# A change to a kernel

A Trainium2 kernel in raw Bass. Each change is traced through the code before it is run; then its result is given, and at the end why.

## The inputs

From the reference program:

~~~python
D_MODEL = 1024
BATCH = 1
SEQ = 256
DEPTH = 1
N_MOD = 6
EPS = 1e-6
GM_CHUNK = 128
GM_HEAD = 128
GM_GROUPS = D_MODEL // GM_HEAD
GM_WIDTH = GM_GROUPS * GM_HEAD
SSM_INNER = 2 * D_MODEL
SSM_HEAD_DIM = 64
SSM_HEADS = SSM_INNER // SSM_HEAD_DIM
SSM_GROUPS = 8
SSM_STATE = 128
SSM_CONV = 4
SSM_CHUNK = 128
CONV_DIM = SSM_INNER + 2 * SSM_GROUPS * SSM_STATE
D_FF = 4 * D_MODEL
IN_SIZES = (GM_WIDTH, GM_WIDTH, SSM_INNER, CONV_DIM, SSM_HEADS, D_MODEL, D_MODEL)
IN_WIDTH = sum(IN_SIZES)
MOBA_HEAD_DIM = 64
MOBA_HEADS = (D_MODEL // 2) // MOBA_HEAD_DIM
MOBA_WIDTH = MOBA_HEADS * MOBA_HEAD_DIM
MOBA_BLOCK = 256
MOBA_TOPK = 3
Q_BLOCK = 128
GLA_HEADS = 4
GLA_VAL_DIM = (D_MODEL // 2) // GLA_HEADS
GLA_KEY_DIM = GLA_VAL_DIM // 2
GLA_VWIDTH = GLA_HEADS * GLA_VAL_DIM
GLA_KWIDTH = GLA_HEADS * GLA_KEY_DIM
GLA_GATE_RANK = 16
GLA_GATE_TAU = 16.0
GLA_CHUNK = 64
MIX_WIDTH = MOBA_WIDTH + GLA_VWIDTH
D_FF_2 = 256 * ((8 * D_MODEL // 3 + 255) // 256)
CONV_WIDTH = 3
def setup_inputs(seed=0):
    out = dict(first_inputs(seed))
    for name, value in second_inputs(seed + 1).items():
        if name != "x":
            out[name + "_2"] = value
    return out
def setup_inputs(seed=0):
    import zlib
    import numpy as np
    out = dict(_drawn_inputs(seed))
    spreads = {}
    factors = {'gm_norm_w': 8.0,
     'gm_bs': 3.605,
     'conv_b': 8.0,
     'd_skip': 5.008,
     'ssm_norm_w': 4.883,
     'attn_norm_g_2': 3.033,
     'b_gate_2': 2.853,
     'gla_norm_g_2': 6.55,
     'ffn_norm_g_2': 3.97,
     'conv_b_2': 4.075,
     'final_norm_g_2': 2.848}
    for name, (base, spread) in spreads.items():
        noise = np.random.default_rng([zlib.crc32(name.encode()), seed]).standard_normal(out[name].shape)
        drawn = base * np.exp(spread * noise) if base else spread * noise
        out[name] = jnp.asarray(drawn.astype(out[name].dtype))
    for name, factor in factors.items():
        out[name] = (out[name] * factor).astype(out[name].dtype)
    return out
~~~

## The kernel

This version passes the check below. Parts that the changes do not touch are left out, as marked.

~~~python
from contextlib import ExitStack, contextmanager
import concourse.bass as bass
from concourse import mybir
ALU = mybir.AluOpType
ACT = mybir.ActivationFunctionType
AX_X = mybir.AxisListType.X
F32 = mybir.dt.float32
F32R = mybir.dt.float32r
U32 = mybir.dt.uint32
P = 128
T = 256
TT = T // P
D = 1024
KT = D // P
EPS = 1e-6
NT = 4
SLOTS = 4
# ... lines 18 to 21 left out
FF_TILES = 32
GLU_TILES = 22
# ... lines 24 to 34 left out
STAGES = [("v", 2, 1), ("u", 2, 1), ("xbc", 8, 1), ("zg", 8, 1), ("gm", 2, 1), ("ssm", 2, 2), ("out", 2, 1),
          ("ff1", 8, 1), ("ff2", 2, 4), ("in2", 6, 1), ("out2", 2, 1), ("up", 11, 1), ("down", 2, 3)]
GROUP, _g = {}, 0
for _name, _c, _n in STAGES:
    GROUP[_name] = _g
    _g += _c * _n
MOD_PAIRS_FIRST = 2
N_MOD_FIRST = MOD_PAIRS_FIRST * KT
N_RAW = _g + 8
EVAC_XBC, EVAC_ZG, EVAC_FF1, EVAC_IN2, EVAC_UP = 4, 12, 20, 27, 33
RES_OUT, RES_FF2, RES_OUT2, RES_DOWN = 0, 8, 16, 24
N_READY = 7
UNITS = 6
SCORE_BANK = [0, 2, 3, 0, 2, 0]
# ... lines 49 to 54 stand in the diff
        return g
    if g <= GROUP["gm"]:
        return GROUP["zg"] + 2 * (g - GROUP["zg"]) - 1
    return 8 + g
class Steps:
    def __init__(self, eng, sem):
        self.eng, self.sem, self.base, self.n = eng, sem, 0, 0
    def __call__(self, ins):
        self.n += 1
        ins.then_inc(self.sem, 1)
        self.eng.wait_ge(self.sem, self.base + self.n)
# ... lines 66 to 72 left out
        self.base, self.n = 0, start + trips * per
# ... lines 74 to 78 left out
def two_blocks(nc, panels, x_t, cols_d, square_d, ws_t, bs_rows, wdt_d, wglr_d, wgu_d, rope_d, levels_d, neg_d, out):
    with ExitStack() as ctx:
        def at(name, kb, shape, dt=F32):
            return nc.alloc_sbuf_tensor_at(name, [P] + shape, dt, offset=16896 + int(kb * 1024))
        def sem(name):
            return ctx.enter_context(nc.semaphore(name))
        raw = at("raw", 0, [SLOTS, 1024])
        w_hi = at("w_hi", 16, [SLOTS, 1024], F32R)
        w_lo = at("w_lo", 32, [SLOTS, 1024], F32R)
        mod_first = at("mod_first", 72, [N_MOD_FIRST, 1024])
        xres = at("xres", 48, [KT, T])
        act_hi = at("act_hi", 56, [KT, T], F32R)
        act_lo = at("act_lo", 64, [KT, T], F32R)
# ... lines 92 to 103 left out
        conv_acc = at("conv_acc", 152, [2, NT, T])
# ... lines 105 to 111 left out
        xdt = at("xdt", 168, [2, T])
        c_in = at("c_in", 172, [HPG, P])
        state = at("state", 174, [T])
        xw = at("xw", 175, [T])
        b_tok = at("b_tok", 201, [P])
        cbm = at("cbm", 201.5, [2, P])
        tmp_a = at("tmp_a", 160, [KT, T])
# ... lines 119 to 124 stand in the diff
        k_sb = at("k_sb", 76, [4, T])
        mv_sb = at("mv_sb", 80, [TT, 512])
        gqk = at("gqk", 84, [4, T])
        gv_sb = at("gv_sb", 88, [TT, 512])
        gr_sb = at("gr_sb", 92, [4, T])
# ... lines 130 to 137 left out
        rope_c = at("rope_c", 127, [2, NT, T])
        q_rot = at("q_rot", 164, [NT, T])
        k_rot = at("k_rot", 168, [NT, T])
        og_stat = at("og_stat", 200.5, [2, GLA_HEADS * TT])
        mix_hi = at("mix_hi", 136, [KT, T], F32R)
        mix_lo = at("mix_lo", 144, [KT, T], F32R)
        prob = at("prob", 152, [6, 512])
        rr_sb = at("rr_sb", 152, [T])
        r1_sb = at("r1_sb", 135, [T])
        pre2_hi = at("pre2_hi", 136, [KT, T], F32R)
        pre2_lo = at("pre2_lo", 144, [KT, T], F32R)
# ... lines 149 to 154 stand in the diff
        fconv_acc = at("fconv_acc", 125, [2, NT, T])
        glu_sb = at("glu_sb", 133, [2, 2, T])
        cols = at("cols", 176, [NCOLS])
        square = at("square", 178.25, [4, P])
        ones = at("ones", 180.25, [P])
# ... lines 160 to 162 left out
        modc = at("modc", 182.25, [48])
# ... lines 164 to 187 left out
        upto, after, ident = (square[:, i, :] for i in range(3))
        proj_ps = ctx.enter_context(nc.psum_tensor("proj_ps", [P, 2, NT * T], F32))
        aux = ctx.enter_context(nc.psum_tensor("aux", [P, 4, 512], F32))
        landed = [sem(f"landed_{s}") for s in range(SLOTS)]
# ... lines 192 to 194 left out
        taken = sem("taken")
        used = sem("used")
        evac_act = sem("evac_act")
# ... lines 198 to 219 left out
        S = {n: sem(n) for line in names.values() for n in line.split()}
# ... lines 221 to 226 left out
        def _(sp):
            sp.dma_start(cols[:], cols_d).then_inc(S["cols_in"], 16)
            sp.dma_start(wdt[:], wdt_d).then_inc(S["wdt_in"], 16)
            for j in range(2):
                sp.dma_start(xres[:, 4 * j:4 * j + 4, :], x_t[:, 4 * j:4 * j + 4, :]).then_inc(x_in[j], 16)
            def load_mod(half, rs):
                for r in rs:
                    for a in range(2):
                        dst = mod_first[:, half * KT + 2 * r:half * KT + 2 * r + 2, 512 * a:512 * a + 512]
                        sp.dma_start(dst, panels[(2 * a + half) * SLOTS + r].rearrange("p (k n) -> p k n", k=2)
                                     ).then_inc(mod_in[half * (KT // 2) + r], 16)
            def free(rg, s):
                sp.wait_ge(taken, rg * SLOTS + (s + 1 - SLOTS))
            def load(rg, s):
                free(rg, s)
                sp.dma_start(raw[:, s, :], panels[bass.ds(rg * SLOTS + (N_MOD_FIRST + s), 1)].rearrange("a p n -> p (a n)")
                             ).then_inc(landed[s], 16)
            def load_mod_pair(rg, first, par, s):
# ... lines 245 to 247 left out
                sp.dma_start(raw[:, s, :].rearrange("p (a n) -> p a n", a=2), pair.rearrange("a p n -> p a n")
                             ).then_inc(landed[s], 16)
            def load_first(n):
                if n >= SLOTS:
                    free(n // SLOTS, n % SLOTS)
                sp.dma_start(raw[:, n % SLOTS, :], panels[N_MOD_FIRST + FIRST_ORDER[n]]).then_inc(landed[n % SLOTS], 16)
# ... lines 254 to 262 left out
            first_mod = GROUP["zg"] + 2
            with sp.Fori(2 * N_HALF // SLOTS, first_mod - 1) as i:
                for s in range(SLOTS):
                    load(i, s)
            with sp.Fori(0, 4) as i:
                for par in range(2):
                    for s in range(SLOTS):
# ... lines 270 to 278 stand in the diff
            sp.wait_ge(S["stored"], 4 * 16)
        def need(eng, s, value):
            if not isinstance(value, int) or value > 0:
                eng.wait_ge(s, value)
# ... lines 283 to 287 left out
        def _(pool):
            step = Steps(pool, S["pool_step"])
            pool.wait_ge(landed[3], 16)
            pool.dma_start(square[:], square_d).then_inc(S["early_in"], 16)
            pool.wait_ge(landed[3], 2 * 16)
            for dst, src in ((wst, ws_t), (bs_sb, bs_rows)):
                pool.dma_start(dst[:], src).then_inc(S["sgu_in"], 16)
# ... lines 295 to 298 left out
            def ssd_side(g, par, first=False):
# ... lines 300 to 308 left out
                if not first:
                    pool.wait_ge(S["g2_ok"], g)
                    nc.gpsimd.tensor_tensor(out=g_sq[:, 0], in0=g_sq[:, 0], in1=g_sq[:, 1], op=ALU.add).then_inc(S["gsq_ok"], 1)
# ... lines 312 to 329 left out
            def sum_squares(n, weighted=False):
                for sq, done, summed in ((tmp_b, "sq_done", "sq_sum"), (tmp_a, "sqw_done", "sqw_sum"))[:1 + weighted]:
                    pool.wait_ge(S[done], (KT * n if sq is tmp_b else 0) + 4)
                    step(nc.gpsimd.tensor_tensor(out=sq[:, 0:2], in0=sq[:, 0:2], in1=sq[:, 2:4], op=ALU.add))
                    nc.gpsimd.tensor_tensor(out=sq[:, 0], in0=sq[:, 0], in1=sq[:, 1], op=ALU.add).then_inc(S[summed], 1)
# ... lines 335 to 337 left out
            pool.wait_ge(used, (GROUP["ff2"] + 8) * SLOTS)
# ... lines 339 to 353 left out
        def _(act):
            def split_hi(g, s, rg=None):
                rg = landed_group(g) if rg is None else rg
                act.wait_ge(landed[s], rg * 16 + 16)
                need(act, used, g * SLOTS + (s + 1 - SLOTS))
                nc.scalar.copy(w_hi[:, s, :], raw[:, s, :]).then_inc(hi_done, 1)
            def split_all(g, rg=None):
                for s in range(SLOTS):
                    split_hi(g, s, rg)
            def evac(dst, g, par, func=ACT.Copy):
                act.wait_ge(used, g * SLOTS + SLOTS)
                if not isinstance(g, int):
                    settle(act)
                src = proj_ps[:, par].rearrange("p (n t) -> p n t", n=dst.shape[1])
                if func == ACT.Copy:
                    return nc.scalar.copy(dst, src).then_inc(evac_act, 1)
                return nc.scalar.activation(dst, src, func).then_inc(evac_act, 1)
            def squares(ks, res=None, weight=None):
                for k in ks:
                    if res is None:
                        act.wait_ge(x_in[k // 4], 16)
                    else:
                        act.wait_ge(S["res_ok"], res + k + 1)
                    nc.scalar.activation(tmp_b[:, k], xres[:, k], ACT.Square).then_inc(S["sq_done"], 1)
                    if weight:
                        nc.scalar.activation(tmp_a[:, k], xres[:, k], ACT.Square, scale=weight(k)).then_inc(S["sqw_done"], 1)
            def unscaled_hi(ks, dst, res, scale):
                for k in ks:
                    act.wait_ge(S["res_ok"], res + k + 1)
                    nc.scalar.activation(dst[:, k], xres[:, k], ACT.Identity, bias=zero8[:, 0:1], scale=scale(k)).then_inc(S["pre_hi"], 1)
# ... lines 384 to 393 left out
            def norm_hi(a, shift, beside, ks=range(KT)):
                for k in ks:
                    act.wait_ge(S["nrm_t"], KT * a + k + 1)
                    nc.scalar.activation(act_hi[:, k], tmp_a[:, k], ACT.Identity, bias=shift(k)).then_inc(S["nrm_hi"], 1)
# ... lines 398 to 416 left out
            def evac_v(j):
                act.wait_ge(used, N_HALF + 2 * j + 2)
                nc.scalar.activation(v_sb[:, :, 512 * j:512 * j + 512], proj_ps[:, j].rearrange("p (n t) -> p n t", n=TT),
                                     ACT.Gelu_apprx_tanh).then_inc(evac_act, 1)
# ... lines 421 to 425 left out
            act.wait_ge(evac_act, 2)
# ... lines 427 to 433 left out
            act.wait_ge(used, 2 * N_HALF)
            nc.scalar.activation(u_sb[:, 0:4], aux[:, 2:4].rearrange("p a (n t) -> p (a n) t", n=2), ACT.Gelu_apprx_tanh
                                 ).then_inc(evac_act, 1)
# ... lines 437 to 450 left out
            def conv_silu(c):
                act.wait_ge(S["conv_done"], NT * (c + 1))
                nc.scalar.activation(xbc[:, NT * c:NT * c + NT], conv_acc[:, c % 2], ACT.Silu).then_inc(S["xbc_done"], 1)
            def last_tap(c, acc, w, b, done, src=None):
                for nt in range(NT):
# ... lines 456 to 458 left out
                    if nt % 2:
                        ins.then_inc(evac_act if nt == NT - 1 else done, 1)
            for c in range(8):
# ... lines 462 to 466 left out
                act.wait_ge(used, (GROUP["xbc"] + c) * SLOTS + SLOTS)
# ... lines 468 to 536 left out
            for dst, src in ((rope_sb, rope_d), (level_sb, levels_d), (neg_sb, neg_d), (wgu, wgu_d), (wglr, wglr_d)):
                act.dma_start(dst[:], src).then_inc(S["late_in"], 16)
# ... lines 539 to 553 left out
            for j in range(2):
# ... lines 555 to 558 left out
                nc.scalar.copy(act_hi[:, 4 * j:4 * j + 4], zg[:, 16 + 4 * j:20 + 4 * j]).then_inc(S["mix_h"], 1)
# ... lines 560 to 568 left out
            def ff1_step(c, par):
# ... lines 570 to 573 left out
                nc.scalar.copy(ff_hi[:, bass.ds(c * NT, NT), :], sq_sb[:, par].rearrange("p (n t) -> p n t", n=NT)
                               ).then_inc(S["ffhi_ok"], 1)
            with act.Fori(0, 4) as i:
                ff1_step(i * 2, 0)
                ff1_step(i * 2 + 1, 1)
            final_w = lambda k: col("final_norm_w", k)
            for g in range(4):
                split_all(GROUP["ff2"] + g + 1)
            scale2 = lambda k: small[:, 88 + k:89 + k]
            act.wait_ge(S["late_in"], 80)
            nc.scalar.copy(wglr_hi[:], wglr[:]).then_inc(S["narrow_hi_ok"], 1)
            unscaled_hi(range(4), pre2_hi, RES_FF2, scale2)
# ... lines 586 to 599 stand in the diff
            root(3, stat[:, 3])
            split_hi(i2 + 1, 0)
            row_scale(2, rr_sb[:])
            norm_hi(2, lambda k: zero8[:, k:k + 1], lambda k: split_hi(i2 + 1, (k + 1) // 2) if k in (1, 3, 5) else None)
            def level_exp(e):
# ... lines 605 to 620 left out
            def turn_part(n, x, par, w):
# ... lines 622 to 626 left out
                if n == 3:
                    ins.then_inc(evac_act, 1)
# ... lines 629 to 650 left out
            def moba_high(half):
                act.wait_ge(S["ym_mm"], half + 1)
                nc.scalar.copy(flat(mix_hi[:, 4 + 2 * half:6 + 2 * half]), aux[:, 2 + half]).then_inc(S["ym_h"], 1)
# ... lines 654 to 668 left out
            nc.scalar.activation(og_stat[:, 0], proj_ps[:, 0, 0:GLA_HEADS * TT], ACT.Sqrt, bias=eps[:]).then_inc(S["og_rt"], 1)
# ... lines 670 to 708 left out
            def gate_silu(c):
                act.wait_ge(S["fc_done"], NT * (c + 1))
                nc.scalar.activation(fconv_acc[:, c % 2, 0:2], fconv_acc[:, c % 2, 0:2], ACT.Silu).then_inc(S["fc_silu"], 1)
            def glu_high(c):
                act.wait_ge(S["glu_f"], c + 1)
                nc.scalar.copy(glu_hi[:, 2 * c:2 * c + 2], glu_sb[:, c % 2]).then_inc(S["glu_h"], 1)
# ... lines 715 to 718 left out
            act.wait_ge(used, (up + 2) * SLOTS)
# ... lines 720 to 725 left out
            for c in range(2, 12):
# ... lines 727 to 732 left out
                if c < 11:
                    act.wait_ge(used, (up + c) * SLOTS + SLOTS)
# ... lines 735 to 744 left out
        def _(dve):
            step = Steps(dve, S["dve_step"])
            tt, ts, stt = nc.vector.tensor_tensor, nc.vector.tensor_scalar, nc.vector.scalar_tensor_tensor
            def split_lo(g, s):
                dve.wait_ge(hi_done, g * SLOTS + (s + 1))
                tt(out=w_lo[:, s, :], in0=raw[:, s, :], in1=w_hi[:, s, :].bitcast(F32), op=ALU.subtract).then_inc(taken, 1)
            def split_all(g):
                for s in range(SLOTS):
                    split_lo(g, s)
            def mod_panel(src, k, done, count, first=0):
                c_k = silu_c[:, k:k + 1]
                if k == first:
                    ts(out=mod_acc[:], in0=src, scalar1=c_k, scalar2=0.0, op0=ALU.mult, op1=ALU.add).then_inc(done, 1)
                else:
                    stt(out=mod_acc[:], in0=src, scalar=c_k, in1=mod_acc[:], op0=ALU.mult, op1=ALU.add).then_inc(done, 1)
# ... lines 760 to 766 left out
            def mod_raw_panel(rg, s, k):
                dve.wait_ge(landed[s], rg * 16 + 16)
                mod_panel(raw[:, s], k, taken, rg * SLOTS + (s + 1))
            def mod_first_evac(half):
                dve.wait_ge(S["mod_mm"], half + 1)
                part = lambda ap: ap.rearrange("p (a n) -> p a n", a=2)[:, :, 4 * half:4 * half + 4]
                tt(out=part(modc[:, 0:16]), in0=part(aux[:, 1, 0:16]), in1=part(col("b_mod", 0, 16)),
                   op=ALU.add).then_inc(S["mod_done"], 1)
                dve.wait_ge(S["mod_done"], half + 1)
            def mod_evac(pair):
                dve.wait_ge(S["mod_mm"], pair + (MOD_PAIRS_FIRST + 1))
                tt(out=modc[:, bass.ds(pair * 8 + 16, 8)], in0=aux[:, 3, 0:8], in1=cols[:, bass.ds(pair * 8 + (COL["b_mod"] + 16), 8)],
                   op=ALU.add).then_inc(S["mod_done"], 1)
# ... lines 780 to 782 left out
            def broadcast(n, src, wait=True):
                tt(out=diag[:], in0=spread(ident, 1, TT), in1=spread(src, 2, P), op=ALU.mult).then_inc(S["rs_done"], 1)
# ... lines 785 to 787 left out
            def norm_apply(a, scale, shift, beside, ks=range(KT), rs=rs_ps):
                for pair in ks[::2]:
# ... lines 790 to 792 left out
                    for k in (pair, pair + 1):
                        dve.wait_ge(S["nrm_hi"], KT * a + k + 1)
                        dve.wait_ge(S["nrm_t"], KT * a + k + 1)
                        stt(out=act_lo[:, k], in0=tmp_a[:, k], scalar=shift(k), in1=act_hi[:, k].bitcast(F32),
                            op0=ALU.add, op1=ALU.subtract).then_inc(S["nrm_lo"], 1)
# ... lines 798 to 800 left out
            def unscaled_lo(ks, hi, lo, scale, count):
                for n, k in enumerate(ks):
                    dve.wait_ge(S["pre_hi"], count + k + 1)
                    stt(out=lo[:, k], in0=xres[:, k], scalar=scale(k), in1=hi[:, k].bitcast(F32), op0=ALU.mult,
                        op1=ALU.subtract).then_inc(S["pre_lo"], 1)
            def softplus_lost(e, u, small_part):
                step(stt(out=small_part, in0=u, scalar=1.0, in1=e, op0=ALU.subtract, op1=ALU.subtract))
            def softplus_add(inverse_u, ln, small_part):
                step(stt(out=small_part, in0=small_part, scalar=-1.0, in1=inverse_u, op0=ALU.mult, op1=ALU.mult))
                step(tt(out=ln, in0=ln, in1=small_part, op=ALU.add))
            def add_residual(par, nts, gate=None, j=None):
                for nt in nts:
                    k = 4 * (par if j is None else j) + nt
                    src = proj_ps[:, par, nt * T:nt * T + T]
                    if gate is None:
                        last = tt(out=xres[:, k], in0=xres[:, k], in1=src, op=ALU.add)
                    else:
# ... lines 818 to 823 stand in the diff
            nc.vector.memset(avg_v[:], 1.0 / P).then_inc(S["ready"], 1)
            nc.vector.memset(eps[:], EPS).then_inc(S["ready"], 1)
            nc.vector.memset(warm[:], 0.0).then_inc(S["ready"], 1)
            nc.vector.memset(zero8[:], 0.0).then_inc(S["ready"], 1)
            for n, (name, credit) in enumerate((("seg_mm", 2), ("cum_mm", 1), ("ecum_ok", 1),
# ... lines 829 to 832 left out
            for k in (8, 32):
                step(ts(out=col("b_mod", k, 8), in0=col("b_mod", k, 8), scalar1=1.0, scalar2=None, op0=ALU.add))
# ... lines 835 to 871 left out
            stt(out=dts[:, 4], in0=dts[:, 3], scalar=-1.0, in1=dts[:, 3], op0=ALU.mult, op1=ALU.max).then_inc(S["dt_abs"], 1)
            split_lo(3, 2)
            dve.wait_ge(S["dt_exp"], 1)
            ts(out=dts[:, 6], in0=dts[:, 5], scalar1=1.0, scalar2=None, op0=ALU.add).then_inc(S["dt_u"], 1)
# ... lines 876 to 896 left out
            dve.wait_ge(evac_act, EVAC_XBC)
# ... lines 898 to 906 left out
            def earlier_taps(c, pair, acc, taps, w, first_tap, last_evac, tap_sem, done, src=None):
                tiles = (2 * pair, 2 * pair + 1)
                behind = (c * NT + 2 * pair) * (taps - 2)
                for n, back in enumerate(range(1, taps)):
                    for nt in tiles:
# ... lines 912 to 914 left out
                        elif n == 0:
                            dve.wait_ge(evac_act, last_evac + c + 1)
# ... lines 917 to 973 left out
            def branch_gm(j):
                dve.wait_ge(S["sig_ok"], 1)
                dve.wait_ge(used, (GROUP["gm"] + j + 1) * SLOTS)
                tt(out=zg[:, 16 + 4 * j:20 + 4 * j], in0=zg[:, 16 + 4 * j:20 + 4 * j],
                   in1=proj_ps[:, j].rearrange("p (n t) -> p n t", n=NT), op=ALU.mult).then_inc(evac_dve, 1)
# ... lines 979 to 1001 left out
            for j in range(2):
# ... lines 1003 to 1008 left out
                dve.wait_ge(used, (GROUP["ssm"] + 2 * j + 2) * SLOTS)
                tt(out=gb, in0=gb, in1=proj_ps[:, j].rearrange("p (n t) -> p n t", n=NT), op=ALU.mult).then_inc(evac_dve, 1)
                dve.wait_ge(evac_dve, 3 + j)
                tt(out=ga, in0=ga, in1=gb, op=ALU.add).then_inc(S["mix_f"], 1)
# ... lines 1013 to 1018 left out
            dve.wait_ge(used, (GROUP["out"] + 1) * SLOTS)
            add_residual(0, range(NT), 16)
            dve.wait_ge(S["bank_done"], 1)
# ... lines 1022 to 1024 left out
            dve.wait_ge(used, (GROUP["out"] + 2) * SLOTS)
            add_residual(1, (2, 3), 16)
            split_lo(GROUP["ff1"], 2)
            dve.wait_ge(S["res_ok"], RES_OUT + KT)
            inverse(1, stat[:, 1])
            broadcast(1, stat[:, 1])
            norm_apply(1, lambda k: modc[:, 32 + k:33 + k], lambda k: modc[:, 24 + k:25 + k], ahead(GROUP["ff1"]))
            def ff1_step(c, par):
                split_all(c + (GROUP["ff1"] + 1))
                dve.wait_ge(evac_act, c + (EVAC_FF1 + 1))
                tt(out=sq_sb[:, par], in0=relu_sb[:, par], in1=relu_sb[:, par], op=ALU.mult).then_inc(S["sq_ok"], 1)
                dve.wait_ge(S["ffhi_ok"], c + 1)
                tt(out=ff_lo[:, bass.ds(c * NT, NT), :], in0=sq_sb[:, par].rearrange("p (n t) -> p n t", n=NT),
                   in1=ff_hi[:, bass.ds(c * NT, NT), :].bitcast(F32), op=ALU.subtract).then_inc(S["ff_ok"], 1)
            with dve.Fori(0, 4) as i:
                ff1_step(i * 2, 0)
                ff1_step(i * 2 + 1, 1)
# ... lines 1042 to 1049 stand in the diff
            dve.wait_ge(S["narrow_hi_ok"], 2)
# ... lines 1051 to 1066 stand in the diff
            step(tt(out=stat[:, 3], in0=stat[:, 2], in1=aux[:, 2, TT:2 * TT], op=ALU.mult))
            tt(out=stat[:, 3], in0=stat[:, 3], in1=stat[:, 2], op=ALU.mult).then_inc(S["ratio_ok"], 1)
            inverse(3, stat[:, 1])
            step(tt(out=stat[:, 1], in0=stat[:, 1], in1=stat[:, 2], op=ALU.mult))
            broadcast(2, stat[:, 1], wait=False)
# ... lines 1072 to 1090 left out
            stt(out=gt[:, 0], in0=og[:, 0:2], scalar=-1.0, in1=og[:, 0:2], op0=ALU.mult, op1=ALU.max).then_inc(S["gx_abs"], 1)
            dve.wait_ge(used, (i2 + 1) * SLOTS)
# ... lines 1093 to 1097 left out
            ts(out=gt[:, 2], in0=gt[:, 1], scalar1=1.0, scalar2=None, op0=ALU.add).then_inc(S["gx_u"], 1)
# ... lines 1099 to 1118 left out
            def level_pick(l):
                dve.wait_ge(S["lev_mm"], l + 1)
                bank = 2 * (l % 2)
# ... lines 1122 to 1133 left out
            def rope_cos(w):
                dve.wait_ge(used, (i2 + 2 + w) * SLOTS)
                tt(out=rope_c[:, w], in0=proj_ps[:, 1 - w].rearrange("p (n t) -> p n t", n=NT), in1=spread(rope_sb[:, 0], 1, NT),
                   op=ALU.mult).then_inc(S["cos_ok"], 1)
            def rope_sin(w, x_rot):
                dve.wait_ge(evac_act, EVAC_IN2 + 2 + w)
                step(tt(out=x_rot[:], in0=x_rot[:], in1=spread(rope_sb[:, 1], 1, NT), op=ALU.mult))
            def rope_sum(w, x, x_rot):
                dve.wait_ge(S["cos_ok"], w + 1)
                tt(out=x[:], in0=rope_c[:, w], in1=x_rot[:], op=ALU.add).then_inc(S["rope_ok"], 1)
# ... lines 1144 to 1181 left out
            def moba_low(half):
                dve.wait_ge(S["ym_h"], half + 1)
                tiles = slice(4 + 2 * half, 6 + 2 * half)
# ... lines 1185 to 1229 left out
            dve.wait_ge(used, GROUP["out2"] * SLOTS + 6)
# ... lines 1231 to 1234 left out
            dve.wait_ge(S["bank_done"], 3)
            add_residual(1, (0, 1))
            lo3((2, 3))
            dve.wait_ge(used, GROUP["out2"] * SLOTS + 8)
# ... lines 1239 to 1243 left out
            dve.wait_ge(S["res_ok"], RES_OUT2 + KT)
# ... lines 1245 to 1250 left out
            dve.wait_ge(used, (up + 1) * SLOTS)
# ... lines 1252 to 1257 left out
            def glu_low(c):
                dve.wait_ge(S["glu_h"], c + 1)
                part = slice(2 * c, 2 * c + 2)
                tt(out=glu_lo[:, part, :], in0=glu_sb[:, c % 2], in1=glu_hi[:, part, :].bitcast(F32),
                   op=ALU.subtract).then_inc(S["glu_ok"], 1)
# ... lines 1263 to 1277 left out
            for c in range(2, 12):
                for s in range(SLOTS):
                    if s >= 2:
                        (glu_product, glu_low)[s - 2](c - 1)
                    elif c > 2:
# ... lines 1283 to 1298 stand in the diff
            for k in range(KT):
                last = stt(out=tmp_a[:, k], in0=xres[:, k], scalar=col("final_g", k), in1=rs_ps, op0=ALU.mult, op1=ALU.mult)
                if k % 2:
                    last.then_inc(S["fin_ok"], 1)
        @block.tensor
        def _(pe):
            mm = nc.tensor.matmul
            def panel(g, s, par, x_hi, x_lo, k0=0, first=False, last=False, rg=None, ks=2, release=1, acc=None, nts=range(NT)):
                rg = landed_group(g) if rg is None else rg
                pe.wait_ge(taken, rg * SLOTS + (s + 1))
                for nt in nts:
                    dst = (proj_ps[:, par] if acc is None else acc)[:, nt * T:nt * T + T]
                    for k in range(ks):
                        hi = w_hi[:, s, k * 512 + nt * P:k * 512 + nt * P + P]
                        lo = w_lo[:, s, k * 512 + nt * P:k * 512 + nt * P + P]
                        xh, xl = x_hi[:, k0 + k], x_lo[:, k0 + k]
                        mm(dst, hi, xh, start=first and k == 0 and nt % 2 == 0, stop=False, skip_group_check=True)
                        mm(dst, hi, xl, start=False, stop=False, skip_group_check=True)
                        ins = mm(dst, lo, xh, start=False, stop=last and k == ks - 1, skip_group_check=True)
# ... lines 1318 to 1323 stand in the diff
                ins.then_inc(S["bank_done"], 1)
                for s in slots:
                    panel(g, s, par, x_hi, x_lo, k0(s), s == first, False, release=release(s), nts=(2, 3))
                    if s == slots[-2]:
                        between()
            def keep_clock(n):
                for _ in range(n):
                    mm(aux[:, 0], ones[:], flat(square[:]), start=True, stop=True)
            def chunk(g, par, rg=None, x_ready=None):
                for s in range(SLOTS):
                    if x_ready:
                        pe.wait_ge(x_ready[0], x_ready[1] + 2 * s + 2)
                    panel(g, s, par, act_hi, act_lo, 2 * s, s == 0, s == SLOTS - 1, rg)
            def token_panel(g, s, par, k0, first=False, last=False):
                pe.wait_ge(taken, landed_group(g) * SLOTS + (s + 1))
# ... lines 1339 to 1346 left out
                ins.then_inc(used, 1)
            def mean_square(n, ks, weighted=False):
                for k in ks:
                    for w, (sq, done, summed) in enumerate(((tmp_b, "sq_done", "sq_sum"), (tmp_a, "sqw_done", "sqw_sum"))[:1 + weighted]):
                        if k == 0:
                            pe.wait_ge(S[summed], 1 if w else n)
                        else:
                            pe.wait_ge(S[done], (0 if w else KT * n) + k + 1)
                        for t in range(TT):
                            ins = mm(aux[:, 2, w * TT + t:w * TT + t + 1], sq[:, k, t * P:t * P + P], avg_d[:, 0:1],
                                     start=k + w + t == 0, stop=k == KT - 1, skip_group_check=True)
                if KT - 1 in ks:
                    ins.then_inc(S["ms_mm"], 1)
# ... lines 1360 to 1399 left out
            for half in range(2):
                for n in range(N_HALF):
                    k0, at_n = 4 * half + 2 * (n % 2), N_HALF * half + n
# ... lines 1403 to 1405 left out
                    if n < 2:
                        pe.wait_ge(S["nrm_lo"], k0 + 2)
# ... lines 1408 to 1415 left out
            pe.wait_ge(evac_act, 2)
# ... lines 1417 to 1420 left out
            pe.wait_ge(evac_act, 3)
# ... lines 1422 to 1430 left out
            for c in range(2):
                pe.wait_ge(evac_act, EVAC_XBC - 1 + c)
                chunk(GROUP["xbc"] + c, c)
            with pe.Fori(0, 3) as i:
                for par in range(2):
                    c = i * 2 + (2 + par)
                    pe.wait_ge(S["conv_done"], c * NT - NT)
                    chunk(c + GROUP["xbc"], par, c + landed_group(GROUP["xbc"]))
            zg0 = landed_group(GROUP["zg"])
            pe.wait_ge(S["conv_done"], 7 * NT)
# ... lines 1441 to 1454 left out
            def ssd(g, par, mod, first=False, last=False):
                x_hi, x_lo = (ya_hi, ya_lo) if last else (act_hi, act_lo)
# ... lines 1457 to 1459 left out
                pe.wait_ge(evac_act, g + EVAC_ZG)
# ... lines 1461 to 1505 left out
                if par == 1:
                    pe.wait_ge(taken, g * (2 * SLOTS) + (zg0 + 3) * SLOTS)
                    mod_sum([aux[:, 3, n:n + 1] for n in range(8)])
            pe.wait_ge(S["sums_ok"], 1)
            pe.wait_ge(S["conv_done"], 8 * NT)
# ... lines 1511 to 1515 left out
            pe.wait_ge(evac_act, EVAC_ZG + 8)
# ... lines 1517 to 1524 left out
            for j in range(2):
                pe.wait_ge(evac_dve, j + 1)
                for g in range(2):
                    for s in range(SLOTS):
                        q = (8 * g + 2 * s) // 4
                        pe.wait_ge(S["yb_ok"], q + 1)
                        panel(GROUP["ssm"] + 2 * j + g, s, j, yb_hi, yb_lo, 8 * g + 2 * s, g == 0 and s == 0, g == 1 and s == 3)
            pe.wait_ge(evac_dve, 3)
            for s in range(SLOTS):
# ... lines 1534 to 1541 stand in the diff
            keep_clock(2)
            pe.wait_ge(S["res_ok"], RES_OUT + KT)
            with pe.Fori(0, 4) as i:
                for par in range(2):
# ... lines 1546 to 1561 stand in the diff
                    for half in range(2):
                        panel(g, s, 0, x_hi, x_lo, 2 * s, s == 0, s == SLOTS - 1, release=half, nts=(2 * half, 2 * half + 1))
                        beside(s, half)
            def beside_in2(s, half):
                if (s, half) == (0, 1):
                    mean_square(2, (6, 7), True)
                if (s, half) == (1, 1):
                    row_of(2)
            def beside_up(s, half):
                if (s, half) == (0, 1):
                    mean_square(3, (0, 4, 5))
                if (s, half) == (1, 0):
                    mean_square(3, (6, 7))
# ... lines 1575 to 1581 stand in the diff
                dst = aux[0:16, 0, 0:T]
                mm(dst, wglr_hi[:, k], pre2_hi[:, k], start=k == 0, stop=False)
                mm(dst, wglr_hi[:, k], pre2_lo[:, k], start=False, stop=False)
                ins = mm(dst, wglr_lo[:, k], pre2_hi[:, k], start=False, stop=k == KT - 1)
            ins.then_inc(S["glr_mm"], 1)
            pe.wait_ge(S["res_ok"], RES_FF2 + KT)
            pe.wait_ge(S["nrm_lo"], 2 * KT + 2)
            panel(i2 + 1, 0, 1, act_hi, act_lo, 0, True)
# ... lines 1590 to 1599 left out
            def level_mm(l):
# ... lines 1601 to 1606 left out
                bank = 2 * (l % 2)
# ... lines 1608 to 1619 left out
            for c in range(2):
                if c == 0:
                    pe.wait_ge(evac_dve, 5)
                else:
                    pe.wait_ge(evac_act, EVAC_IN2 + 2)
# ... lines 1625 to 1627 left out
            def unit(w):
# ... lines 1629 to 1662 left out
            def out2_panel(n):
                j, k0 = OUT2_PANELS[n]
                panel(o2 + n // SLOTS, n % SLOTS, j, mix_hi, mix_lo, k0, k0 == 0, k0 == 6)
            pe.wait_ge(evac_act, EVAC_IN2 + 3)
# ... lines 1667 to 1672 left out
            pe.wait_ge(evac_act, EVAC_IN2 + 4)
            token_panel(i2 + 5, 0, 1, 0, True)
            pe.wait_ge(evac_act, EVAC_IN2 + 5)
# ... lines 1676 to 1702 left out
            pe.wait_ge(evac_act, EVAC_IN2 + 6)
# ... lines 1704 to 1721 left out
            by_banks(o2 + 1, (2, 3), 1, mix_hi, mix_lo, lambda s: 2 * s, between=lambda: None)
            pe.wait_ge(S["res_ok"], RES_OUT2 + KT // 2)
            first_chunk(GROUP["up"], pre3_hi, pre3_lo, KT, beside_up)
            pe.wait_ge(S["res_ok"], RES_OUT2 + KT)
            for c in range(1, 3):
                if c == 2:
                    pe.wait_ge(evac_dve, 6)
                chunk(GROUP["up"] + c, c % 2, x_ready=(S["nrm_lo"], 3 * KT))
            with pe.Fori(0, 4) as i:
                for par in (1, 0):
                    c = i * 2 + (4 - par)
# ... lines 1733 to 1751 stand in the diff
            row_of(5)
def kernel(**inputs):
    import numpy as np
    import concourse.bacc as bacc
    from concourse.bass_utils import run_bass_kernel_spmd
# ... lines 1757 to 1770 left out
    half = GLU_TILES * P
# ... lines 1772 to 1774 left out
    down = np.concatenate([w["w_ffn_down_2"][0], np.zeros((256, D), np.float32)], 0)
# ... lines 1776 to 1780 left out
    def tiles(v):
# ... lines 1782 to 1812 left out
        "panels": stream, "x_t": by_row_tile(w["x"][0].T), "cols": table, "square": square,
# ... lines 1814 to 1824 left out
~~~

## The check

Each version is built for the chip and then run in the instruction-level simulator with its race detector on. The run must end, and the outputs must be finite and agree with the reference within bounds. A version can fail by a data race, a semaphore race, a deadlock, NaN or inf, wrong values, a read of memory that it has not written, or a refusal by the build. The simulator fills memory that was never written with NaN and refuses most reads of bytes that still belong to an earlier tile. The race detector takes semaphore waits and drains, with what follows from them, as order. Queue order serves between TensorE's matmuls and transposes, except in the row-tile case below; on another engine it does not order a compute instruction's write after an earlier compute instruction's read, whatever the distance. It also counts as data races, when nothing orders them, two engines on one PSUM bank and 32-partition quadrant, reads included; two matmuls from different row tiles of one tiling mode into one bank and quadrant; and two Pool instructions in which different Q7 cores both read or both write the same 16 partitions, the cores being counted from each operand's start partition. A wait on an engine's compute instruction covers its earlier compute instructions. Most reads of SBUF or PSUM bytes last written under another tensor's name are refused, padding included.

## Change 1, to the kernel above

~~~diff
--- before.py
+++ after.py
@@ -49,6 +49,8 @@
 FIRST_ORDER = [0, 1, 4, 5, 8, 9, 2, 3, 6, 7, 10, 11]
 PE_MOD = 2
 N_HALF = 6
+FF2_UNIT = [(h, kk) for h in range(2) for kk in range(8)]
+DOWN_UNIT = [(0, 0), (0, 1), (0, 2), (0, 3), (1, 0), (1, 1), 8, 9, 10, (1, 2), (1, 3), 11]
 OUT2_PANELS = [(0, 0), (0, 2), (1, 0), (1, 2), (0, 4), (0, 6), (1, 4), (1, 6)]
 def landed_group(g):
     if g <= GROUP["zg"]:
@@ -119,6 +121,7 @@
         tmp_b = at("tmp_b", 168, [KT, T])
         ff_hi = at("ff_hi", 72, [FF_TILES, T], F32R)
         ff_lo = at("ff_lo", 104, [FF_TILES, T], F32R)
+        ff_pair = at("ff_pair", 72, [2, FF_TILES, T], F32R)
         relu_sb = at("relu_sb", 136, [2, NT * T])
         sq_sb = at("sq_sb", 144, [2, NT * T])
         q_sb = at("q_sb", 72, [4, T])
@@ -149,6 +152,7 @@
         prob_t = at("prob_t", 164, [6, 512])
         glu_hi = at("glu_hi", 72, [GLU_TILES, T], F32R)
         glu_lo = at("glu_lo", 94, [GLU_TILES, T], F32R)
+        glu_pair = at("glu_pair", 72, [2, GLU_TILES, T], F32R)
         pre3_hi = at("pre3_hi", 94, [KT, T], F32R)
         pre3_lo = at("pre3_lo", 102, [KT, T], F32R)
         up0 = at("up0", 110, [NT, T])
@@ -270,9 +274,30 @@
                         load(i * 4 + (first_mod - 1 + 2 * par), s)
                     for s in range(SLOTS):
                         load_mod_pair(i * 4 + (first_mod + 2 * par), i * 4 + first_mod, par, s)
-            with sp.Fori(first_mod + 15, N_RAW) as i:
+            def load_unit(rg, s, base, h, kk):
+                free(rg, s)
+                at_n = base * SLOTS + N_MOD_FIRST + 4 * (kk // 2)
+                four = panels[at_n:at_n + 4, :, 512 * (kk % 2) + 256 * h:512 * (kk % 2) + 256 * h + 256]
+                sp.dma_start(raw[:, s, :].rearrange("p (k n) -> p k n", k=4), four.rearrange("k p n -> p k n")
+                             ).then_inc(landed[s], 16)
+            ff2, down = landed_group(GROUP["ff2"]), landed_group(GROUP["down"])
+            with sp.Fori(first_mod + 15, ff2) as i:
                 for s in range(SLOTS):
                     load(i, s)
+            for j in range(2):
+                for m, (h, kk) in enumerate(FF2_UNIT):
+                    load_unit(ff2 + 4 * j + m // SLOTS, m % SLOTS, ff2 + 4 * j, h, kk)
+            with sp.Fori(ff2 + 8, down) as i:
+                for s in range(SLOTS):
+                    load(i, s)
+            for j in range(2):
+                for m, unit in enumerate(DOWN_UNIT):
+                    rg, s = down + 3 * j + m // SLOTS, m % SLOTS
+                    if isinstance(unit, tuple):
+                        load_unit(rg, s, down + 3 * j, *unit)
+                    else:
+                        free(rg, s)
+                        sp.dma_start(raw[:, s, :], panels[(down + 3 * j) * SLOTS + N_MOD_FIRST + unit]).then_inc(landed[s], 16)
             for q in range(4):
                 sp.wait_ge(S["fin_ok"], q + 1)
                 sp.dma_start(out[:, 2 * q:2 * q + 2, :], tmp_a[:, 2 * q:2 * q + 2, :]).then_inc(S["stored"], 16)
@@ -586,14 +611,17 @@
             squares(range(4), RES_FF2, final_w)
             for g in range(4, 7):
                 split_all(GROUP["ff2"] + g + 1)
+                if g == 5:
+                    unscaled_hi((4, 5), pre2_hi, RES_FF2, scale2)
+                    squares((4, 5), RES_FF2, final_w)
             root_table()
-            unscaled_hi((4, 5), pre2_hi, RES_FF2, scale2)
-            squares((4, 5), RES_FF2, final_w)
+            unscaled_hi((6,), pre2_hi, RES_FF2, scale2)
+            squares((6,), RES_FF2, final_w)
             i2 = GROUP["in2"]
             for s in range(SLOTS - 1):
                 split_hi(i2, s)
-            squares((6, 7), RES_FF2, final_w)
-            unscaled_hi((6, 7), pre2_hi, RES_FF2, scale2)
+            squares((7,), RES_FF2, final_w)
+            unscaled_hi((7,), pre2_hi, RES_FF2, scale2)
             split_hi(i2, 3)
             root(2)
             act.wait_ge(S["ratio_ok"], 1)
@@ -818,6 +846,19 @@
                         last = stt(out=xres[:, k], in0=src, scalar=modc[:, gate + k:gate + k + 1], in1=xres[:, k],
                                    op0=ALU.mult, op1=ALU.add)
                     last.then_inc(S["res_ok"], 1)
+            def add_unit(par, ks, gate=None):
+                for half in range(2):
+                    for k in ks:
+                        src = proj_ps[:, par, (2 * (k % 2) + half) * T:(2 * (k % 2) + half) * T + T]
+                        if gate is None:
+                            last = tt(out=xres[:, k], in0=xres[:, k], in1=src, op=ALU.add)
+                        else:
+                            last = stt(out=xres[:, k], in0=src, scalar=modc[:, gate + k:gate + k + 1], in1=xres[:, k],
+                                       op0=ALU.mult, op1=ALU.add)
+                        if half:
+                            last.then_inc(S["res_ok"], 1)
+                    if not half:
+                        step(last)
             nc.vector.memset(ones[:], 1.0).then_inc(S["ready"], 1)
             nc.vector.memset(avg_d[:], 1.0 / D).then_inc(S["ready"], 1)
             nc.vector.memset(avg_g[:], 1.0 / 256).then_inc(S["ready"], 1)
@@ -1042,8 +1083,9 @@
             step(tt(out=small[:, 88:96], in0=col("final_norm_w", 0, KT), in1=col("attn_g", 0, KT), op=ALU.mult))
             for g in range(4):
                 split_all(GROUP["ff2"] + g + 1)
-            dve.wait_ge(used, (GROUP["ff2"] + 4) * SLOTS)
-            add_residual(0, range(NT), 40)
+                if g % 2:
+                    dve.wait_ge(used, (GROUP["ff2"] + g + 1) * SLOTS)
+                    add_unit(g // 2, (g - 1, g), 40)
             def lo2(ks):
                 unscaled_lo(ks, pre2_hi, pre2_lo, lambda k: small[:, 88 + k:89 + k], 0)
             lo2(range(4))
@@ -1051,16 +1093,20 @@
             tt(out=wglr_lo[:], in0=wglr[:], in1=wglr_hi[:].bitcast(F32), op=ALU.subtract).then_inc(S["narrow_ok"], 1)
             for g in range(4, 7):
                 split_all(GROUP["ff2"] + g + 1)
+                if g == 5:
+                    dve.wait_ge(used, (GROUP["ff2"] + 6) * SLOTS)
+                    add_unit(0, (4, 5), 40)
+                    lo2((4, 5))
             i2 = GROUP["in2"]
             dve.wait_ge(S["bank_done"], 2)
-            add_residual(1, (0, 1), 40)
+            add_unit(1, (6,), 40)
+            lo2((6,))
             split_lo(i2, 0)
-            lo2((4, 5))
             split_lo(i2, 1)
             dve.wait_ge(used, (GROUP["ff2"] + 8) * SLOTS)
-            add_residual(1, (2, 3), 40)
+            add_unit(1, (7,), 40)
             split_lo(i2, 2)
-            lo2((6, 7))
+            lo2((7,))
             split_lo(i2, 3)
             dve.wait_ge(S["res_ok"], RES_FF2 + KT)
             inverse(2, stat[:, 2])
@@ -1283,16 +1329,23 @@
                         fconv_taps(c - 1, s)
                     if c > 2 or s >= 2:
                         split_lo(up + c + 1, s)
-            for g in range(1, 3):
-                split_all(GROUP["down"] + g + 1)
-            dve.wait_ge(used, (GROUP["down"] + 3) * SLOTS)
-            add_residual(1, range(NT), j=0)
+            down = GROUP["down"]
+            split_all(down + 2)
+            split_lo(down + 3, 0)
+            dve.wait_ge(used, (down + 2) * SLOTS + 1)
+            add_unit(1, (0, 1))
+            for s in range(1, SLOTS):
+                split_lo(down + 3, s)
+            dve.wait_ge(used, (down + 3) * SLOTS)
+            add_unit(0, (2, 3))
             for g in range(3, 5):
-                split_all(GROUP["down"] + g + 1)
+                split_all(down + g + 1)
+            dve.wait_ge(used, (down + 5) * SLOTS + 1)
+            add_unit(1, (4, 5))
             dve.wait_ge(S["bank_done"], 4)
-            add_residual(0, (0, 1), j=1)
-            dve.wait_ge(used, (GROUP["down"] + 6) * SLOTS)
-            add_residual(0, (2, 3), j=1)
+            add_unit(0, (6,))
+            dve.wait_ge(used, (down + 6) * SLOTS)
+            add_unit(0, (7,))
             dve.wait_ge(S["res_ok"], RES_DOWN + KT)
             inverse(5, stat[:, 1])
             broadcast(5, stat[:, 1])
@@ -1318,6 +1371,27 @@
                 if release:
                     ins.then_inc(used, release)
                 return ins
+            def first_k(kk):
+                return 8 * (kk // 2) + kk % 2
+            def unit_panel(g, s, par, x_hi, x_pair, k0, ks, first=False, release=1, tiles=(0, 1), at_tile=0):
+                pe.wait_ge(taken, landed_group(g) * SLOTS + (s + 1))
+                for tile in tiles:
+                    bank = proj_ps[:, par, tile * 512:tile * 512 + 512]
+                    for k in range(ks):
+                        n, k_at = k * 1024 // ks + (at_tile + tile) * P, k0 + k * ks // 2
+                        hi, lo = w_hi[:, s, n:n + P], w_lo[:, s, n:n + P]
+                        mm(bank.rearrange("p (a t) -> p a t", a=2), hi, x_pair[:, :, k_at], start=first and k == 0, stop=False,
+                           skip_group_check=True)
+                        ins = mm(bank[:, T:2 * T], lo, x_hi[:, k_at], start=False, stop=False, skip_group_check=True)
+                if release:
+                    ins.then_inc(used, release)
+                return ins
+            def by_tiles(g, slots, par, x_hi, x_pair, k0, release=lambda s: 1):
+                for s in slots:
+                    ins = unit_panel(g, s, par, x_hi, x_pair, k0(s), 4, release=0, tiles=(0,))
+                ins.then_inc(S["bank_done"], 1)
+                for s in slots:
+                    unit_panel(g, s, par, x_hi, x_pair, k0(s), 4, release=release(s), tiles=(1,))
             def by_banks(g, slots, par, x_hi, x_lo, k0, first=None, between=None, release=lambda s: 1):
                 for s in slots:
                     ins = panel(g, s, par, x_hi, x_lo, k0(s), s == first, False, release=0, nts=(0, 1))
@@ -1534,8 +1608,8 @@
                 pe.wait_ge(S["mix_ok"], s // 2 + 1)
                 panel(GROUP["out"], s, 0, act_hi, act_lo, 2 * s, s == 0, s == 3)
             pe.wait_ge(evac_dve, 4)
-            by_banks(GROUP["out"] + 1, range(SLOTS), 1, act_hi, act_lo, lambda s: 2 * s, 0, lambda: mean_square(1, (0, 4, 5)))
-            keep_clock(1)
+            by_banks(GROUP["out"] + 1, range(SLOTS), 1, act_hi, act_lo, lambda s: 2 * s, 0, lambda: None)
+            mean_square(1, (0, 4, 5))
             mean_square(1, (6, 7))
             keep_clock(1)
             row_of(1)
@@ -1546,16 +1620,19 @@
                     c = i * 2 + par
                     pe.wait_ge(evac_act, c + (EVAC_FF1 - 1))
                     chunk(c + GROUP["ff1"], par, c + landed_group(GROUP["ff1"]), (S["nrm_lo"], KT))
-            for j in range(2):
-                pe.wait_ge(evac_act, EVAC_FF1 + 7 + j)
-                for g in range(4 - j):
-                    for s in range(SLOTS):
-                        pe.wait_ge(S["ff_ok"], (8 * g + 2 * s) // 4 + 1)
-                        panel(GROUP["ff2"] + 4 * j + g, s, j, ff_hi, ff_lo, 8 * g + 2 * s, g == 0 and s == 0, g == 3 and s == 3)
-                        if (j, g, s) == (1, 1, 0):
-                            mean_square(2, (0,), True)
-            by_banks(GROUP["ff2"] + 7, range(SLOTS), 1, ff_hi, ff_lo, lambda s: 24 + 2 * s,
-                     between=lambda: mean_square(2, (4, 5), True))
+            for u in range(4):
+                if u < 2:
+                    pe.wait_ge(evac_act, EVAC_FF1 + 7 + u)
+                else:
+                    pe.wait_ge(S["res_ok"], RES_FF2 + 2 * u - 2)
+                for kk in range(8 - 4 * (u == 3)):
+                    pe.wait_ge(S["ff_ok"], 2 * (kk // 2) + 2)
+                    unit_panel(GROUP["ff2"] + 2 * u + kk // SLOTS, kk % SLOTS, u % 2, ff_hi, ff_pair, first_k(kk), 4, kk == 0)
+                    if (u, kk) == (2, 3):
+                        mean_square(2, (0,), True)
+                    if (u, kk) == (3, 2):
+                        mean_square(2, (4, 5), True)
+            by_tiles(GROUP["ff2"] + 7, range(SLOTS), 1, ff_hi, ff_pair, lambda s: first_k(4 + s))
             def first_chunk(g, x_hi, x_lo, count, beside):
                 for s in range(SLOTS):
                     pe.wait_ge(S["pre_lo"], count + 2 * s + 2)
@@ -1575,7 +1652,7 @@
                 if (s, half) == (2, 0):
                     row_of(4)
             i2 = GROUP["in2"]
-            pe.wait_ge(S["res_ok"], RES_FF2 + KT // 2)
+            pe.wait_ge(S["res_ok"], RES_FF2 + 6)
             first_chunk(i2, pre2_hi, pre2_lo, 0, beside_in2)
             pe.wait_ge(S["narrow_ok"], 2)
             for k in range(KT):
@@ -1733,19 +1810,23 @@
                     pe.wait_ge(S["fc_done"], c * NT - NT)
                     chunk(c + GROUP["up"], par, c + landed_group(GROUP["up"]))
             for j in range(2):
-                par = (j + 1) % 2
-                pe.wait_ge(S["fc_done"], (10 + j) * NT)
-                for g in range(3 - j):
-                    for s in range(SLOTS):
-                        n = g * SLOTS + s
-                        if n == 11:
-                            continue
-                        pe.wait_ge(S["glu_ok"], n + 1)
-                        panel(GROUP["down"] + 3 * j + g, s, par, glu_hi, glu_lo, 2 * n, n == 0, n == 10, release=1 + (n == 10))
-                        if (j, n) == (1, 4):
-                            mean_square(4, (0,))
-            by_banks(GROUP["down"] + 5, range(3), 0, glu_hi, glu_lo, lambda s: 16 + 2 * s,
-                     between=lambda: mean_square(4, (4, 5)), release=lambda s: 1 + (s == 2))
+                for m, unit in enumerate(DOWN_UNIT[:11 - 2 * j]):
+                    g, s = GROUP["down"] + 3 * j + m // SLOTS, m % SLOTS
+                    if m in (0, 4):
+                        h = m // 4
+                        pe.wait_ge(*((S["res_ok"], RES_DOWN + 2 + 2 * h) if j else (S["fc_done"], (10 + h) * NT)))
+                    if isinstance(unit, tuple):
+                        h, kk = unit
+                        pe.wait_ge(S["glu_ok"], 4 * (kk // 2) + 4)
+                        unit_panel(g, s, 1 - h, glu_hi, glu_pair, first_k(kk), 4, kk == 0, release=1 + (m == 10))
+                    else:
+                        pe.wait_ge(S["glu_ok"], unit + 1)
+                        for h in range(2):
+                            unit_panel(g, s, 1 - h, glu_hi, glu_pair, 2 * unit, 2, release=h, at_tile=2 * h)
+                    if (j, m) == (1, 6):
+                        mean_square(4, (0,))
+            by_tiles(GROUP["down"] + 5, (1, 2), 0, glu_hi, glu_pair, lambda s: first_k(1 + s), release=lambda s: s)
+            mean_square(4, (4, 5))
             keep_clock(1)
             mean_square(4, (6, 7))
             keep_clock(1)
~~~

### Trace

1. The hunks, in order.
   - Tables `FF2_UNIT` (16 entries) and `DOWN_UNIT` (12 entries).
   - New SBUF name `ff_pair` at 72 KiB, `[2, 32, T]` F32R.
   - New SBUF name `glu_pair` at 72 KiB, `[2, 22, T]` F32R.
   - SP: `load_unit` replaces `load` for the ff2 weights and most of the down weights; it touches `raw`, `landed` and `taken`.
   - ACT: the order of `unscaled_hi`/`squares` for tiles 4 to 7.
   - DVE: `add_unit` (`proj_ps`, `xres`, `res_ok`), then new orders in ff2 and down.
   - PE: `unit_panel` and `by_tiles`; `mean_square(1, (0, 4, 5))` moved and one `keep_clock` dropped; new ff2 and down loops; the in2 wait raised to `RES_FF2 + 6`.

2. Does the weight layout match the K tiles? An old panel holds k = 2·panel + column//512. `load_unit` takes panels `4 * (kk // 2)` to +3 at column `512 * (kk % 2) + 256 * h`, so k = 8(kk//2) + kk%2 + 2i. `first_k(kk)` is 8(kk//2) + kk%2, and with ks=4 `k_at` = k0 + 2k. For kk=0: 0,2,4,6. For kk=3: 9,11,13,15. For kk=7: 25,27,29,31. The column is n = k·256 + tile·128, which matches `"p (k n) -> p k n", k=4`. For whole panels ks=2 gives n = k·512 + (2h+tile)·128 and `k_at` = 2·unit + k. The indices agree.

3. Are bank placement and accumulation sound? `proj_ps` is `[P, 2, 1024]` F32, so each par has two 2 KiB banks. Tile 0 uses columns 0:512 and tile 1 uses 512:1024, one bank each. The matmul with `x_pair[:, :, k_at]` writes 2×256 = 512 columns: hi·x_hi, then hi·x_lo. The `lo` matmul adds lo·x_hi into T:2T. The start flag stands on k==0 of the first panel, once per bank, and the PSUM page of the Trainium skill says such a matmul clears that bank's bits. `add_unit` reads columns (2(k%2)+half)·T, both halves, so all three products reach `xres`. `if not half: step(last)` waits between the two updates of one tile. The arithmetic holds.

4. Can PE overwrite a bank that DVE still reads? In ff2, u=2 waits `RES_FF2 + 2`, after unit 0's two final adds, and u=3 waits `RES_FF2 + 4`. The in2 chunk goes to par 0 and waits `RES_FF2 + 6`, after `add_unit(0, (4, 5), 40)`. In down with j=1, m=0 waits `RES_DOWN + 2` and m=4 waits `RES_DOWN + 4`; pars 1 and 0 were read by the adds of (0,1) and (2,3). Each reuse has its own wait.

5. Do the ff2 counts allow progress? DVE's g=1 waits used ≥ (ff2+2)·4 after splitting up to ff2+2; unit 0 is groups ff2 and ff2+1, eight releases. At g=5 it has split group ff2+6 and waits (ff2+6)·4, the end of unit 2. PE at (3,2) calls `mean_square(2, (4, 5), True)`, which needs ACT squares for tiles 4 and 5; ACT makes them after `split_all(ff2 + 6)` from adds that only need unit 2. No cycle appears.

6. Do the down counts allow progress? With j=0, m=8 is panel 10 and is group down+2, slot 0; `release=h` gives one release, so used reaches (down+2)·4+1 with h=0 complete on par 1. DVE has split all of down+1 earlier and `split_all(down + 2)` by then. m=10 releases 2, covering unused slot 11. With j=1, nine entries run to m=8, then `by_tiles` takes slots 1 and 2 with releases 1 and 2, ending at (down+6)·4. `glu_ok` waits: units (h,0..1) need 4, (h,2..3) need 8, panels need 9 to 11; each covers the tiles read.

7. Does moving `mean_square(1, (0, 4, 5))` hurt? It still waits `sq_sum` and `sq_done` before reading `tmp_b`, and it writes `aux[:, 2]`, separate from `proj_ps`. `lambda: None` merely leaves the second half of `by_banks` uninterrupted. This is harmless.

8. Are the new operands legal? `x_pair[:, :, k_at]` is partition, 2, 256 with dim 0 as the partition; output is 512 fp32, one bank. The skill's PSUM page limits a matmul to one bank, which is met exactly. The DMA in `load_unit` has the partition as dim 0 on the SBUF side.

9. Who writes the bytes of `ff_pair`? It spans 72 to 136 KiB. `ff_hi` is a separate allocation at 72 (32 KiB) and `ff_lo` another at 104 (32 KiB). The writers are `nc.scalar.copy(ff_hi[:, bass.ds(c * NT, NT), :], ...)` and `tt(out=ff_lo[:, bass.ds(c * NT, NT), :], ...)`. The diff leaves both unchanged, and no printed line writes `ff_pair`. The addresses agree: half 0 is `ff_hi`, half 1 is `ff_lo`, and `pe.wait_ge(S["ff_ok"], 2 * (kk // 2) + 2)` orders the values. The check, however, refuses most reads of bytes last written under another tensor's name.

10. Does any path give the pair ownership? `ff_pair` comes from its own `at("ff_pair", 72, ...)`, not from a view of `ff_hi`; it is passed as `x_pair` and read only. First read: u=0, kk=0, tile=0, k=0, `x_pair[:, :, 0]`, which touches bytes last written as `ff_hi` and as `ff_lo`. No timing alters that.

11. `glu_pair` at 72 spans 44 KiB: `glu_hi` at 72 and `glu_lo` at 94, again written as `nc.scalar.copy(glu_hi[...])` and `tt(out=glu_lo[...])`. It repeats the same condition later in the run.

12. Weighing: weight indices, bank reuse, semaphore counts and arithmetic all close. The one fault is ownership under the new names, certain on every schedule and first met at the opening ff2 matmul. The forecast is a refused read of bytes that still belong to `ff_hi`/`ff_lo`, before any value could be compared.

Verdict before the run: it reads memory that it has not written, or goes out of bounds (chance of passing: 10 in 100).

### Result

The version read memory that it had not written, or went out of bounds.

~~~text
RuntimeError: Attempt to read data for sbuf tensor ff_pair_86 (id: 43) accessed memory that's potentially conflicting with
  - ff_hi_84 (line 84, 
~~~

## Trying a fix

Steps 9 and 10 already found it: tensor `ff_pair_86` is read through `x_pair[:, :, k_at]`, while the writes were made as `ff_hi_84`; the message is cut after that owner's line. Step 11's `glu_pair` repeats the slip. Each pair must own its bytes, with both halves as views of it.

~~~diff
--- before.py
+++ after.py
@@ -120,7 +120,6 @@
         tmp_a = at("tmp_a", 160, [KT, T])
         tmp_b = at("tmp_b", 168, [KT, T])
-        ff_hi = at("ff_hi", 72, [FF_TILES, T], F32R)
-        ff_lo = at("ff_lo", 104, [FF_TILES, T], F32R)
         ff_pair = at("ff_pair", 72, [2, FF_TILES, T], F32R)
+        ff_hi, ff_lo = ff_pair[:, 0], ff_pair[:, 1]
         relu_sb = at("relu_sb", 136, [2, NT * T])
         sq_sb = at("sq_sb", 144, [2, NT * T])
@@ -151,7 +150,6 @@
         pre2_lo = at("pre2_lo", 144, [KT, T], F32R)
         prob_t = at("prob_t", 164, [6, 512])
-        glu_hi = at("glu_hi", 72, [GLU_TILES, T], F32R)
-        glu_lo = at("glu_lo", 94, [GLU_TILES, T], F32R)
         glu_pair = at("glu_pair", 72, [2, GLU_TILES, T], F32R)
+        glu_hi, glu_lo = glu_pair[:, 0], glu_pair[:, 1]
         pre3_hi = at("pre3_hi", 94, [KT, T], F32R)
         pre3_lo = at("pre3_lo", 102, [KT, T], F32R)
~~~

Writers and readers now go through one allocation per pair, at the same addresses: 72 and 104 KiB for the first, 72 and 94 KiB for the second. No semaphore or space total changes. The views must accept `bass.ds` and `bitcast`, as other slices here do. What remains is a fault hidden behind the refused read, in the new ff2 or down order; the recounted waits close, so a pass is likely. Chance of passing: 85 in 100.

The patched version passed the check.

The pass confirms that the views accept the writes and that no further fault shows in the check; the patched version was not run on a chip. The patch only quiets the check: it gives the bytes one name, while addresses, instructions and waits stay the same. No order is added, and no overlap or part of the change is given up. The `glu_pair` hunk was not tested alone and is not proven needed by a run.

## Why change 1 failed

The rule that decides the case stands in the check's text: most reads of SBUF or PSUM bytes last written under another tensor's name are refused, and the read of `ff_pair` is one of them. Before the change, `panel` took `ff_hi, ff_lo` and `glu_hi, glu_lo` as separate operands and read each under the name of its writer.

The addresses and values were right all along. By the code, a chip would read the intended data after the `ff_ok` wait: only the checker objects.

The trace in hindsight. The forecast was right. Steps 9 and 10 decided it: they compared the addresses of `ff_pair`, `ff_hi` and `ff_lo` and found that the printed writers use only the old names. The result confirms the mismatch for `ff_pair`, though not step 10's exact place for the first read. Step 11 named the same mismatch in `glu_pair`; the failing run stopped before it could show. The patched version keeps the indexing, bank reuse and counts of steps 2 to 8 and passes, which settles those doubts for the simulator and not for a chip.

To carry over. When a change adds a second fixed-address allocation over existing buffers so that one operand can span both, check under which name the bytes are written; under this check, equal addresses and a correct wait do not make the read legal, while views of one allocation do.
